# A change to a kernel

A Trainium2 kernel in raw Bass. Each change is traced through the code before it is run; then its result is given, and at the end why.

## The inputs

From the reference program:

~~~python
D_MODEL = 1024
BATCH = 1
SEQ = 256
DEPTH = 2
N_A_LAYERS = DEPTH // 2
N_B_LAYERS = DEPTH - N_A_LAYERS
CHUNK = 128
A_EXPAND = 2
A_WIDTH = A_EXPAND * D_MODEL
A_GROUPS = 16
A_GROUP_DIM = A_WIDTH // A_GROUPS
HEAD_DIM = 64
N_Q_HEADS = D_MODEL // HEAD_DIM
N_KV_HEADS = max(1, N_Q_HEADS // 8)
Q_PER_KV = N_Q_HEADS // N_KV_HEADS
B_WIDTH = N_Q_HEADS * HEAD_DIM
KV_WIDTH = N_KV_HEADS * HEAD_DIM
WINDOW = 128
ROPE_THETA = 10000.0
EPS = 1e-5
N_MIXERS = 2
N_RET_LAYERS = (DEPTH + 1) // 2
N_MLA_LAYERS = DEPTH // 2
DN_ALPHA = (2.0 * DEPTH) ** 0.25
DN_BETA = (8.0 * DEPTH) ** -0.25
LN_EPS = 1e-5
ROPE_BASE = 10000.0
RET_HEADS = 4
RET_DK = D_MODEL // RET_HEADS
RET_DV = 2 * RET_DK
RET_HK = RET_HEADS * RET_DK
RET_HV = RET_HEADS * RET_DV
RET_IN = 2 * RET_HK + 2 * RET_HV
RET_CHUNK = 128
MLA_HEADS = 8
MLA_NOPE = 128
MLA_ROPE = 64
MLA_VDIM = 128
MLA_Q_RANK = 384
MLA_KV_RANK = 256
MLA_IN = MLA_Q_RANK + MLA_KV_RANK + MLA_ROPE
MLA_QBLOCK = 128
PEER_HEADS = 8
def setup_inputs(seed=0):
    out = dict(first_inputs(seed))
    for name, value in second_inputs(seed + 1).items():
        if name != "x":
            out[name + "_2"] = value
    return out
def setup_inputs(seed=0):
    import zlib
    import numpy as np
    out = dict(_drawn_inputs(seed))
    spreads = {}
    factors = {'a_norm_g': 5.345,
     'a_ln_g': 8.0,
     'a_ln_b': 8.0,
     'a_bs': 8.0,
     'kv_norm_g': 8.0,
     'b_kv': 4.573,
     'b_norm_g': 8.0,
     'b_bq': 8.0,
     'b_sinks': 3.894,
     'ret_gn_g_2': 8.0,
     'ret_gn_b_2': 8.0,
     'mla_q_norm_2': 8.0,
     'mla_kv_norm_2': 8.0,
     'peer_u_2': 2.94}
    for name, (base, spread) in spreads.items():
        noise = np.random.default_rng([zlib.crc32(name.encode()), seed]).standard_normal(out[name].shape)
        drawn = base * np.exp(spread * noise) if base else spread * noise
        out[name] = __import__('jax').numpy.asarray(drawn.astype(out[name].dtype))
    for name, factor in factors.items():
        out[name] = (out[name] * factor).astype(out[name].dtype)
    return out
~~~

## The kernel

This version passes the check below. Parts that the changes do not touch are left out, as marked.

~~~python
from contextlib import ExitStack
import numpy as np
import concourse.bass as bass
from concourse import mybir
P = 128
T = 256
NB = T // P
D = 1024
DC = D // P
W_A = 2048
RING = 2
SPLIT = 4
# ... lines 13 to 52 left out
X_STAGES = [
# ... lines 54 to 71 left out
X0, _ = first_index(X_STAGES)
# ... lines 73 to 94 left out
def build(nc, h_kept, slabs, x_in, cols_in, rows_in, ws_in, keys_in, pos_row, pos_col, rope_in, diff_in, out):
# ... lines 96 to 99 left out
    with ctx:
# ... lines 101 to 103 left out
        def sem(name):
            if name not in made:
                made[name] = ctx.enter_context(nc.semaphore(name))
            return made[name]
# ... lines 108 to 113 left out
        ring = [sb(f"ring{i}", [P, 2048]) for i in range(RING)]
        w_hi = sb("w_hi", [P, SPLIT, 1024], f32r)
        w_lo = sb("w_lo", [P, SPLIT, 1024], f32r)
# ... lines 117 to 131 left out
        rstd = sb("rstd", [P, 8])
# ... lines 133 to 158 left out
        xs = area(0, NB, D)
# ... lines 160 to 251 left out
        def pair_taken(l, m):
            return sem(f"pair_taken{l}_{m % 2}"), m // 2
# ... lines 254 to 262 left out
        slab_loaded = [[sem(f"slab_loaded{i}_{half}") for half in range(2)] for i in range(RING)]
        hi_ready = sem("hi_ready")
        split_ready = sem("split_ready")
# ... lines 266 to 288 left out
        def x_read(eng, stage, i=None):
            tiles = range(max(0, XTILES[stage] - 4), XTILES[stage]) if i is None else [i]
# ... lines 291 to 308 left out
                    eng.wait_ge(g_free[s % 4], tiles_before(s) + 1)
        R_a = area(29440, 4, 320)
        probsT = {"b": [flat(B_pT0)[:, 512 * i:512 * (i + 1)] for i in range(4)]
                       + [flat(B_pT1)[:, 512 * i:512 * (i + 1)] for i in range(8)],
                  "m": [flat(M_pT)[:, 512 * i:512 * (i + 1)] for i in range(MLA_H)]}
        @block.sync
        def _(sp):
# ... lines 316 to 325 stand in the diff
                        sp.wait_ge(split_ready, it * (2 * RING) + (2 * (j - RING) + half + 1))
                        load(j, half, slabs[bass.ds(it * RING + j, 1)].rearrange("a p n -> (a p) n"))
            for s in range(N_SLABS // RING * RING, N_SLABS):
                for half in range(2):
                    sp.wait_ge(split_ready, 2 * (s - RING) + half + 1)
                    load(s % RING, half, slabs[s])
            for i in range(2 * NB):
                b, half = i // 2, slice(i % 2 * 512, (i % 2 + 1) * 512)
                sp.wait_ge(sem("h_ffn1"), i + 1)
                sp.dma_start(out[b * P:(b + 1) * P, half], h[:, b, half]).then_inc(sem("out_stored"), 16)
            sp.wait_ge(sem("out_stored"), 16 * 2 * NB)
        @block.tensor
        def _(pe):
# ... lines 339 to 346 left out
            def half_ready(s, r, half):
                pe.wait_ge(split_ready, r * 8 + (2 * s + half + 1))
# ... lines 349 to 358 left out
            def wide_half(stage, g, p, half, src, blocks, parts=range(2)):
                q = 2 * ((SLAB0[stage] + g * WIDE[stage] + p) % 2) + half
                for i in parts:
                    c = 4 * p + 2 * half + i
                    for b in blocks:
                        last = triple(G[wide_slab(stage, g, b) % 4][:, :],
                                      [x[:, c, b * P:(b + 1) * P] for x in src],
                                      [x[:, q, i * 512:(i + 1) * 512] for x in (w_hi, w_lo)],
                                      c == 0, c == 4 * WIDE[stage] - 1)
                return last
            def project_wide(stage, src, ready=None, first=0, needed=lambda p, half: 2 * p + half + 1, following=None):
                per, groups = WIDE[stage], SLABS[stage] // WIDE[stage]
                def inputs_ready(g, p, half):
                    half_ready(SLAB0[stage] + g * per + p, 0, half)
                    if ready is not None:
                        pe.wait_ge(ready, needed(p, half))
                for g in range(first, groups):
# ... lines 376 to 378 left out
                    for p in range(per - 2 if tail else per):
                        for half in range(2):
                            inputs_ready(g, p, half)
                            wide_half(stage, g, p, half, src, range(NB)).then_inc(half_done, 1)
                    if tail:
                        for p in (per - 2, per - 1):
                            for half in range(2):
                                inputs_ready(g, p, half)
                                last = wide_half(stage, g, p, half, src, [0])
                        last.then_inc(sem(f"front_{stage}"), 1)
                        for p, half in ((per - 2, 0), (per - 2, 1), (per - 1, 0)):
                            wide_half(stage, g, p, half, src, [1]).then_inc(half_done, 1)
# ... lines 391 to 397 stand in the diff
                    for n, (c, part) in enumerate(chunks[half]):
                        if c % 4 == 0:
                            pe.wait_ge(sem(rounded), 2 * b + c // 4 + 1)
                        nc.tensor.matmul(out, hi[:, c, :], w_hi[:, 2 * (s % 2) + half, part],
                                         start=first and half == 0 and n == 0, stop=False, skip_group_check=True)
                def rest_of_weights(half, stop=False):
                    q = half_ready(s, 0, half)
                    for c, part in chunks[half]:
                        nc.tensor.matmul(out, hi[:, c, :], w_lo[:, q, part], start=False,
                                         stop=stop and (c, part) == chunks[half][-1], skip_group_check=True)
                def rest_of_activations(half):
                    for c, part in chunks[half]:
                        if c % 4 == 0:
                            rest(2 * b + c // 4)
                        last = nc.tensor.matmul(out, lo[:, c, :], w_hi[:, 2 * (s % 2) + half, part], start=False,
                                                stop=final and c == DC - 1 and transposed is None, skip_group_check=True)
                    if b == 1:
                        last.then_inc(half_done, 1)
                if transposed is not None:
                    for half in range(2):
                        rounded_parts(half)
                    rest_of_weights(0)
                    for half in range(2):
                        rest_of_activations(half)
                    transposed(0)
                    rest_of_weights(1, final)
                    transposed(1)
# ... lines 425 to 434 stand in the diff
                    for half in range(2):
                        rounded_parts(half)
                        rest_of_weights(half)
                        rest_of_activations(half)
            def lead_wide(stage, src, transpose_second, rounded, rest, by_slab=False):
                for p, b in ((0, 0), (0, 1), (1, 0), (1, 1)) if by_slab else ((0, 0), (1, 0), (0, 1), (1, 1)):
                    if p == 0:
                        bank_free(wide_slab(stage, 0, b), 0)
                    chunks = [[(4 * p + 2 * half + i, slice(i * 512, (i + 1) * 512)) for i in range(2)] for half in range(2)]
# ... lines 444 to 450 stand in the diff
                bank = G[s % 4]
                for half in range(2):
                    if half and between is not None:
                        between()
                    q = half_ready(s, r, half)
                    kh = (k + 1) // 2
                    for i in range(kh if half == 0 else k - kh):
                        c = half * kh + i
                        for a in range(2):
                            act = [x[:, c, a * P:(a + 1) * P] if rows else x[:, c, :] for x in src]
                            w = [x[:, q, i * 256:(i + 1) * 256] if rows else x[:, q, i * 256 + a * P:i * 256 + (a + 1) * P]
                                 for x in (w_hi, w_lo)]
# ... lines 463 to 465 left out
            def lead_rows(stage, src, transpose_second, rounded, rest):
                for b in range(NB):
                    for s in (SLAB0[stage], SLAB0[stage] + 1):
                        if b == 0:
                            bank_free(s, 0)
                        chunks = [[(4 * half + i, slice(i * T, (i + 1) * T)) for i in range(4)] for half in range(2)]
                        lead_part(s, G[s % 4][:, b * T:(b + 1) * T], b, chunks, src, rounded, rest, b == 0, True,
                                  transposed=transpose_second if b == 0 and s > SLAB0[stage] else None)
            def project_merged(l, m):
# ... lines 475 to 481 left out
                for half in range(2):
                    q = half_ready(s, 0, half)
                    parts = [(4 * half + i, a, slice(i * 256 + a * P, i * 256 + (a + 1) * P)) for i in range(4) for a in range(2)]
                    for c, a, w in parts:
                        nc.tensor.matmul(GG[pair][:, a, :], w_hi[:, q, w], hT_both[:, c, :, :].rearrange("p s t -> p (s t)"),
                                         start=c == 0, stop=False, skip_group_check=True)
                    for c, a, w in parts:
                        last = nc.tensor.matmul(GG[pair][:, a, 0:T], w_lo[:, q, w], hT_hi[:, c, :], start=False,
                                                stop=c == DC - 1, skip_group_check=True)
                    last.then_inc(half_done, 1)
            def project(stage, src, k, rows, count=None):
                s0, n = SLAB0[stage], SLABS[stage] if count is None else count
                for j, r in rounds(n):
                    project_slab(s0 + j, r, src, k, rows)
            def project_rows(stage, src, k):
                project(stage, src, k, True)
            def project_cols(stage, src, k):
                project(stage, src, k, False)
# ... lines 500 to 504 left out
            def transpose_rows(stage, src, chunks=DC, tiles=None):
                for i in range(XTILES[stage]) if tiles is None else tiles:
                    tile = x_begin(stage, i)
                    for a in range(min(2, chunks - 2 * i)):
# ... lines 509 to 513 left out
            def transpose_block(stage, src, ready, b, halves=(0, 1)):
                for i in halves:
                    pe.wait_ge(sem(ready), 2 * b + i + 1)
                    tile = x_begin(stage, 2 * b + i)
                    for c in range(4):
                        o = (4 * i + c) * P
                        last = nc.tensor.transpose(tile[:, c * P:(c + 1) * P], src[:, b, o:o + P], ident[:, :])
                    last.then_inc(x_full, 1)
            def keep_busy(bank, n):
                for _ in range(n):
# ... lines 524 to 530 left out
            def release_used():
                for stage, i in used:
                    pe.wait_ge(x_full, X0[stage] + i + 1)
                    pe.sem_inc(half_done, 1)
                used.clear()
            def attention(name, scores, transposes, values, between=None):
                for kind, k in attention_order(name):
                    stage = f"{name}_{kind}{k}"
                    if kind == "t":
                        if between is not None:
                            between(k, 0)
# ... lines 542 to 559 left out
                    elif kind == "v":
                        last = values(k, tile)
                    else:
                        for to, src in transposes(k):
                            last = nc.tensor.transpose(tile[:, to:to + P], src, ident[:, :])
                    last.then_inc(x_full, 1)
                    if kind == "t":
                        release_used()
                        if between is not None:
                            between(k, 1)
            hT = (hT_hi, hT_lo)
            cT = (M_cTh, M_cTl)
            def busy_at_start(n):
# ... lines 573 to 581 stand in the diff
            project_cols("a_u", hT, DC)
            pe.wait_ge(sem("vn_ready"), 1)
            pe.wait_ge(sem("ws_masked"), 8)
            for i in range(8):
                if i == 4:
                    project_slab(SLAB0["a_g"], 0, hT, DC, False)
                tile = x_begin("a_sv", i)
# ... lines 589 to 594 left out
            for n in range(1, SLABS["a_g"]):
                project_slab(SLAB0["a_g"] + n, 0, hT, DC, False)
            project_wide("a_out", (A_yh, A_yl), sem("a_y_ready"),
                         following=lambda: transpose_block("b_tr", xs, "xs_b", 0))
            lead_wide("b_q", hT, lambda i: transpose_block("b_tr", xs, "xs_b", 1, [i]), "rounded_b_tr",
                      lambda i: pe.wait_ge(sem("b_rest"), i + 1))
            project_wide("b_q", hT, first=1)
            x_read(pe, "b_tr")
            project_rows("b_kv", (hKV_hi, hKV_lo), DC)
            project_slab(SLAB0["b_g"], 0, hT, DC, False)
            def gate_chunk(n):
# ... lines 606 to 610 left out
                for a in range(2):
                    last = triple(G[s % 4][:, a * T:(a + 1) * T],
                                  [x[:, q, (c % 4) * 256 + a * P:(c % 4) * 256 + (a + 1) * P] for x in (w_hi, w_lo)],
                                  [x[:, c, :] for x in hT], c == 0 and a == 0, c == DC - 1)
# ... lines 615 to 698 left out
            def experts(l):
# ... lines 700 to 799 left out
                pe.sem_inc(half_done, 1)
# ... lines 801 to 816 left out
            def keys_values(n, tile):
                q = 2 * (SLAB0[f"m_kv{n // 4}"] % 2) + n // 2 % 2
                for a in range(2):
                    part = tile[:, a * T:(a + 1) * T]
                    for c in range(2):
                        w0 = (2 * (n % 2) + c) * T
                        first, final = (a, c) == (0, 0), c == 1
# ... lines 824 to 852 left out
            for j in range(SLABS["m_q"]):
                for half in range(2):
# ... lines 855 to 862 left out
                    for c in range(3):
                        for a in range(2):
                            o = tile[:, a * T:(a + 1) * T]
                            if j == 0:
                                last = triple(o, [x[:, 2 + c, a * P:(a + 1) * P] for x in cT],
                                              [x[:, q, c * T:(c + 1) * T] for x in (w_hi, w_lo)],
                                              c == 0 and a == 0, c == 2)
                            else:
                                last = triple(o, [x[:, q, c * T + a * P:c * T + (a + 1) * P] for x in (w_hi, w_lo)],
# ... lines 872 to 919 left out
            experts(1)
        @block.scalar
        def _(act):
            def row(dst, name, loaded="rows_loaded", a=0, n=None):
                n = ROWN[name] if n is None else n
                src = rows_in[0:1, ROW0[name] + a:ROW0[name] + a + n]
                act.dma_start(dst, src.broadcast_to([P, n])).then_inc(sem(loaded), 16)
# ... lines 927 to 934 stand in the diff
            row(R_invf, "invf_row", "pos_loaded")
            def split_half(s, half, r=0):
                j = s % 2
                act.wait_ge(slab_loaded[j][half], r * 32 + 16 * (s // 2 + 1))
                n = 2 * s + half - SPLIT
                if n >= 0:
                    act.wait_ge(half_done, r * 8 + (n + 1))
                n = columns_of(s)
                nc.scalar.activation(w_hi[:, 2 * j + half, 0:n], ring[j][:, half * 1024:half * 1024 + n],
                                     ACT.Copy).then_inc(hi_ready, 1)
            def split(s, r=0):
                for half in range(2):
                    split_half(s, half, r)
            def slabs_of(stage, first=0, count=None):
                count = SLABS[stage] if count is None else count
                s0 = SLAB0[stage] + first
                if count % 4 or count < 8:
                    for j in range(count):
                        yield j, first + j
                        if s0 + j + RING < N_SLABS:
                            split(s0 + j + RING)
                else:
                    with act.Fori(0, count // 4) as it:
                        for j in range(4):
                            yield j, it * 4 + (first + j)
                            split(s0 + j + RING, it)
            def only_split(stage, first=0, count=None):
                for _ in slabs_of(stage, first, count):
                    pass
            def root(name, n):
                act.wait_ge(sem(f"var_{name}"), 1)
                nc.scalar.activation(rstd[:, 0:n], rstd[:, 0:n], ACT.Sqrt).then_inc(sem(f"std_{name}"), 1)
            def root_block(name, b):
                act.wait_ge(sem(f"var_{name}"), b + 1)
                nc.scalar.activation(rstd[:, b:b + 1], rstd[:, b:b + 1], ACT.Sqrt).then_inc(sem(f"std_{name}"), 1)
# ... lines 970 to 972 left out
            def round_tile(stage, to, n, g=None, done=None, after=None):
                b, i = n // 2, n % 2
                tile, _ = x_tile(act, stage, n)
                if after is not None:
                    act.wait_ge(sem(after), n + 1)
                if g is None:
                    last = nc.scalar.activation(to[:, 4 * i:4 * i + 4, b * P:(b + 1) * P],
                                                tile[:, :].rearrange("p (c t) -> p c t", c=4), ACT.Copy)
                else:
                    for c in range(4):
                        last = nc.scalar.activation(to[:, 4 * i + c, b * P:(b + 1) * P], tile[:, c * P:(c + 1) * P],
                                                    ACT.Copy, scale=col(g, 4 * i + c))
# ... lines 985 to 1004 left out
            def round_T(stage, to, scale=None, tiles=4):
                for i in range(tiles):
                    tile, _ = x_tile(act, stage, i)
                    for dst, g in zip(to, scale or [None]):
# ... lines 1009 to 1011 left out
                        for a in range(min(2, dst.shape[1] - 2 * i)):
                            last = nc.scalar.activation(dst[:, 2 * i + a, :], tile[:, a * T:(a + 1) * T], ACT.Copy,
                                                        scale=col(g, 2 * i + a))
                    last.then_inc(sem(f"rounded_{stage}"), 1)
            def take_T(stage, dst, tiles=(0, 2)):
                for i in tiles:
                    tile, free = x_tile(act, stage, i)
                    nc.scalar.activation(flat(dst[:, 2 * i:2 * i + 2, :]), tile[:, :], ACT.Copy).then_inc(free, 1)
            def take_cols(stage, dst, func=ACT.Copy, every=1, first=0, count=None):
# ... lines 1021 to 1024 left out
            def take_wide(stage, dst, blocks, then={}, done=None):
                def take(g, b):
                    tile, free = w_tile(act, stage, g, b)
                    nc.scalar.activation(dst[:, b, g * 512:(g + 1) * 512], tile[:, :], ACT.Copy
                                         ).then_inc(sem(done) if done else free, 1)
                for j in range(SLABS[stage]):
                    if j % 2:
                        take(j // 2, 0)
                    elif j and 1 in blocks:
                        take(j // 2 - 1, 1)
                    if SLAB0[stage] + j + RING < N_SLABS:
                        split(SLAB0[stage] + j + RING)
# ... lines 1037 to 1040 left out
            def take_rows(stage, dst, every=1):
                for j, n in slabs_of(stage):
                    if j % every == 0:
                        tile, free = g_tile(act, stage, j, n)
                        nc.scalar.activation(dst[:, :, at(n, 256)], tile[:, :].rearrange("p (b n) -> p b n", b=NB),
                                             ACT.Copy).then_inc(free, 1)
            def attention(name, sinks, scale, round_to=None, then={}):
                for kind, k in attention_order(name):
                    stage = f"{name}_{kind}{k}"
                    if kind == "s":
# ... lines 1051 to 1056 left out
                        for u in range(n):
                            keys = s.shape[2]
                            last = nc.scalar.activation(s[:, u, :], tile[:, u * keys:(u + 1) * keys], ACT.Exp,
                                                        bias=negm[:, row + u:row + u + 1], scale=scale,
                                                        accum_out=rsum[:, row + u:row + u + 1])
                        last.then_inc(free, 1)
                    elif kind == "t":
                        tile, free = x_tile(act, stage, 0)
                        nc.scalar.activation(probsT[name][k], tile[:, :], ACT.Copy).then_inc(free, 1)
                    elif kind == "v" and round_to is not None:
                        tile, _ = x_tile(act, stage, 0)
                        nc.scalar.activation(flat(round_to[:, 2 * k:2 * k + 2, :]), tile[:, :], ACT.Copy
                                             ).then_inc(sem(f"rounded_{name}"), 1)
                    if (kind, k) in then:
                        then[kind, k]()
            root_block("a", 0)
# ... lines 1073 to 1087 stand in the diff
                act.wait_ge(sem("angles"), 1)
                nc.scalar.activation(sinT, R_a[:, 2, 0:T], ACT.Sin)
                nc.scalar.activation(cosT, R_a[:, 3, 0:T], ACT.Sin)
                nc.scalar.activation(rope_row[:, :, 1, :], R_a[:, 2, T:].rearrange("p (b f) -> p b f", b=NB), ACT.Sin)
                nc.scalar.activation(rope_row[:, :, 0, :], R_a[:, 3, T:].rearrange("p (b f) -> p b f", b=NB),
                                     ACT.Sin).then_inc(sem("rotary_ready"), 1)
            def decay_logs():
# ... lines 1095 to 1117 left out
            for i in range(8):
                s = SLAB0["a_g"] + i
                act.wait_ge(half_done, 2 * (s + 1))
                nc.scalar.activation(G[s % 4][:, :], G[s % 4][:, :], ACT.Silu).then_inc(sem("a_silu"), 1)
                if i < 7:
                    split(s + RING)
                act.wait_ge(sem("a_times"), i + 1)
                nc.scalar.activation(flat(A_yh[:, 2 * i:2 * i + 2, :]), G[s % 4][:, :], ACT.Copy
                                     ).then_inc(sem("a_rounded"), 1)
            split(SLAB0["a_g"] + 7 + RING)
            def keep_residual(b, g):
                s = wide_slab("a_out", g, b)
                act.wait_ge(sem("xs_b"), 2 * b + g + 1)
                nc.scalar.activation(h[:, b, g * 512:(g + 1) * 512], G[s % 4][:, :], ACT.Copy).then_inc(g_free[s % 4], 1)
# ... lines 1132 to 1139 left out
            split_half(SLAB0["b_q"] + RING, 0)
            round_tile("b_tr", hKV_hi, 0, "kv_g", "rounded_kv", "b_rest")
            split_half(SLAB0["b_q"] + RING, 1)
            round_tile("b_tr", hKV_hi, 1, "kv_g", "rounded_kv", "b_rest")
            split_half(SLAB0["b_q"] + 1 + RING, 0)
# ... lines 1145 to 1153 left out
            nc.scalar.activation(flat(B_kTo)[64:128, :], tile[64:128, :], ACT.Copy).then_inc(free, 1)
# ... lines 1155 to 1183 left out
            for i in range(8):
                tile, free = x_tile(act, "r_y", i)
                nc.scalar.activation(R_y[:, i % 2, (i // 2) * RET_DV:(i // 2 + 1) * RET_DV], tile[:, :],
                                     ACT.Copy).then_inc(free, 1)
# ... lines 1188 to 1197 left out
            def experts(l):
# ... lines 1199 to 1204 left out
                def take_query_columns():
                    for i in range(2):
                        tile, free = x_tile(act, f"p_qt{l}", i)
                        nc.scalar.activation(flat(K_q[:, 2 * i:2 * i + 2, :]), tile[:, :], ACT.Copy).then_inc(free, 1)
# ... lines 1209 to 1214 left out
                def copy_part(m):
# ... lines 1216 to 1218 left out
                    nc.scalar.activation(addend[:, :, :], parts_of(m)[1], ACT.Copy).then_inc(sem(f"part_copied{l}"), 1)
                for n in range(8):
# ... lines 1221 to 1226 left out
                    elif n < 2:
# ... lines 1228 to 1231 left out
                        act.sem_inc(free, 1)
                    else:
                        nc.scalar.activation(flat(K_q)[:, at(n, 512)], tile[:, :], ACT.Copy).then_inc(free, 1)
# ... lines 1235 to 1269 left out
                def hot1(x):
# ... lines 1271 to 1279 left out
                    nc.scalar.activation(hot[:, x % 3, :, :], hot[:, x % 3, :, :], ACT.Relu, bias=1.0,
                                         scale=-1.0).then_inc(sem(f"hot1_{l}"), 1)
# ... lines 1282 to 1300 left out
                for n in range(GATED + SPAN, 64):
                    if n == 63:
                        act.wait_ge(half_done, 2 * SLAB0[f"v{l}"] - 1)
                        x_read(act, f"p_w{l}")
                        for j in range(4):
                            nc.scalar.activation(hT_hi[:, j, :], big[:, at(j, T)], ACT.Copy).then_inc(sem(f"gated_hi{l}"), 1)
# ... lines 1307 to 1322 left out
            def round_latents(stage, i, chunks):
                tile, _ = x_tile(act, stage, i)
# ... lines 1325 to 1327 left out
            def latent_norm(name, r, a, z):
                act.wait_ge(sem(f"var_{name}"), 1)
                nc.scalar.activation(rstd[:, r:r + NB], rstd[:, r:r + NB], ACT.Sqrt).then_inc(sem(f"std_{name}"), 1)
# ... lines 1331 to 1334 left out
            def take_keys_values(stage, i, n):
                tile, free = x_tile(act, stage, i)
                if n % 2 == 0:
                    nc.scalar.activation(flat(M_kn[:, n:n + 2, :]), tile[:, :], ACT.Copy).then_inc(free, 1)
                else:
                    nc.scalar.activation(M_v[:, :, (n - 1) * P:(n + 1) * P], tile[:, :].rearrange("p (b n) -> p b n", b=NB),
                                         ACT.Copy).then_inc(free, 1)
# ... lines 1342 to 1344 left out
            for n in range(3):
                tile, free = g_tile(act, "m_in", n, n)
                nc.scalar.activation(M_c[:, :, at(n, 256)], tile[:, :].rearrange("p (b n) -> p b n", b=NB),
                                     ACT.Copy).then_inc(free, 1)
# ... lines 1349 to 1367 left out
            nc.scalar.activation(M_krTo[64:128, :], tile[64:128, 0:T], ACT.Copy).then_inc(free, 1)
            for i in range(4):
                tile, free = x_tile(act, "m_qo" if i == 3 else "m_qn", i % 3)
                nc.scalar.activation(flat(M_qn)[:, 512 * i:512 * (i + 1)], tile[:, :], ACT.Copy).then_inc(free, 1)
# ... lines 1372 to 1384 left out
        def _(dve):
# ... lines 1386 to 1391 left out
            def stats(name, rows, centered, gathered=None, middle=None):
# ... lines 1393 to 1407 left out
                if centered:
                    V.tensor_scalar(rstd[:, 0:n], mv[:, 0:n, 1], EPS, None, ALU.add).then_inc(sem(f"var_{name}"), 1)
# ... lines 1410 to 1430 left out
            def norm_block(name, tiles, w, b, between=None):
# ... lines 1432 to 1439 left out
                for g, (tile, free) in enumerate(tiles):
# ... lines 1441 to 1443 left out
                    dve.sem_inc(free, 1)
# ... lines 1445 to 1447 left out
            def rest_tile(stage, hi, lo, n, g=None, rounded=None, done=None):
                b, i = n // 2, n % 2
                tile, free = x_tile(dve, stage, n)
                dve.wait_ge(sem(rounded or f"rounded_{stage}"), n + 1)
                if g is None:
                    last = V.tensor_tensor(lo[:, 4 * i:4 * i + 4, b * P:(b + 1) * P],
                                           tile[:, :].rearrange("p (c t) -> p c t", c=4),
                                           hi[:, 4 * i:4 * i + 4, b * P:(b + 1) * P], ALU.subtract)
                else:
                    for c in range(4):
                        last = V.scalar_tensor_tensor(lo[:, 4 * i + c, b * P:(b + 1) * P], tile[:, c * P:(c + 1) * P],
                                                      col(g, 4 * i + c), hi[:, 4 * i + c, b * P:(b + 1) * P],
                                                      ALU.mult, ALU.subtract)
                last.then_inc(sem(done) if done else free, 1)
# ... lines 1462 to 1474 left out
            def split(hi, lo, x):
                link(V.tensor_copy(hi, x))
                return V.tensor_tensor(lo, x, hi, ALU.subtract)
# ... lines 1478 to 1481 left out
            def rotate(x, n, table, tmp, done):
# ... lines 1483 to 1491 left out
                V.tensor_tensor(x1, t[0], t[1], ALU.subtract)
                V.tensor_tensor(x2, t[2], t[3], ALU.add).then_inc(done, 1)
            def rotate_bank(x, n, table, tmp, outs, done):
# ... lines 1495 to 1503 left out
                for y in outs:
                    V.tensor_tensor(y[:, :, :, 0:32], x1, t[0], ALU.subtract)
                    last = V.tensor_tensor(y[:, :, :, 32:64], x2, t[1], ALU.add)
                last.then_inc(done, 1)
            def rest_half(s, half):
                dve.wait_ge(hi_ready, 2 * s + half + 1)
                V.tensor_tensor(w_lo[:, 2 * (s % 2) + half, :], ring[s % 2][:, half * 1024:(half + 1) * 1024],
                                w_hi[:, 2 * (s % 2) + half, :], ALU.subtract).then_inc(split_ready, 1)
            def attention(name, sinks, scale, prepare, take_values, taken_at, then={}, taken_ahead={}):
                def maximum(k):
# ... lines 1514 to 1516 left out
                    if sinks:
                        head = row % 16
                        sink = B_sink[:, head:head + s.shape[1]]
                        link(V.scalar_tensor_tensor(mx[:, m], mx[:, m], scale, sink, ALU.mult, ALU.max))
                        V.tensor_tensor(esink[:, m], sink, mx[:, m], ALU.subtract)
                    V.tensor_scalar(negm[:, m], mx[:, m], -1.0 if sinks else -scale, None, ALU.mult
# ... lines 1523 to 1535 left out
                for k in range(UNITS[name]):
                    normalize(k)
                    for i in taken_ahead[k] if k in taken_ahead else []:
                        take_values(i)
                    if k + 2 < UNITS[name]:
                        maximum(k + 2)
                    if k in then:
                        then[k]()
                    for i in taken_at[k] if k in taken_at else []:
# ... lines 1545 to 1552 stand in the diff
                if b == 1:
# ... lines 1554 to 1565 stand in the diff
                V.tensor_copy(R_a[:, 1, 0:T], pos_i[:, :])
                link(V.tensor_copy(mx[:, 0:NB], posc_i[:, :]))
                V.tensor_scalar(R_a[:, 0, 0:T], R_a[:, 1, 0:T], col("invf", 0), None, ALU.mult)
                for b in range(NB):
                    last = V.tensor_scalar(R_a[:, 0, T + 32 * b:T + 32 * b + 32], R_invf, mx[:, b:b + 1], None, ALU.mult)
                link(last)
                link(V.tensor_scalar(R_a[:, 1, :], R_a[:, 0, :], 1.0 / (2 * np.pi), 12582912.0, ALU.mult, ALU.add))
                link(V.tensor_scalar(R_a[:, 1, :], R_a[:, 1, :], 12582912.0, None, ALU.subtract))
            def angles_within_pi():
                src = 0
                for part in (6.28125, 0.0019350051879882812, 3.019916050561733e-07):
                    link(V.scalar_tensor_tensor(R_a[:, 2, :], R_a[:, 1, :], -part, R_a[:, src, :], ALU.mult, ALU.add))
                    src = 2
# ... lines 1579 to 1607 left out
            for b in range(NB):
                parts = [slice(q * 1024, (q + 1) * 1024) for q in range(2)]
                banks = [XX[q][:, :, :].rearrange("p a n -> p (a n)") for q in range(2)]
                for part, bank in zip(parts, banks):
                    last = V.tensor_scalar(bank, A_v[:, b, part], mv[:, b, 0:1], rstd[:, b:b + 1], ALU.subtract, ALU.mult)
# ... lines 1613 to 1629 left out
            for i in range(8):
# ... lines 1631 to 1638 left out
                dve.sem_inc(g_free[s % 4], 1)
# ... lines 1640 to 1646 left out
            def normed(tiles, b):
                for g, (tile, _) in enumerate(tiles):
                    V.tensor_scalar(half_row(xs, b, g), tile, rstd[:, b:b + 1], None, ALU.mult).then_inc(sem("xs_b"), 1)
# ... lines 1650 to 1664 left out
            for i in range(4):
# ... lines 1666 to 1672 left out
                dve.sem_inc(free, 1)
# ... lines 1674 to 1682 left out
            dve.sem_inc(free, 1)
            take_T("b_qtr", B_qT)
            def b_unit(k):
                n = units["b"][k][0].shape[1]
                tile, _ = x_tile(dve, f"b_s{k}", 0)
# ... lines 1688 to 1698 left out
            dve.wait_ge(split_ready, 2 * (SLAB0["b_g"] + 3))
# ... lines 1700 to 1703 left out
            def final_norm(tiles, b):
                inverse_root("fin", b)
                for g, (tile, free) in enumerate(tiles):
# ... lines 1707 to 1709 left out
                    dve.sem_inc(free, 1)
# ... lines 1711 to 1720 left out
            def r_v_rest(i):
# ... lines 1722 to 1725 left out
                V.tensor_tensor(R_vl[:, b, part], tile[:, :], R_vh[:, b, part], ALU.subtract).then_inc(free, 1)
# ... lines 1727 to 1734 left out
            for i in range(8):
# ... lines 1736 to 1741 left out
                dve.sem_inc(free, 1)
            dve.sem_inc(sem("r_qk_ready"), 8)
            def r_s_rest(i):
                tile, free = x_tile(dve, "r_s", i)
                dve.wait_ge(sem("rounded_r_s"), i + 1)
                V.tensor_tensor(flat(R_sl[:, i, :, :]), tile[:, :], flat(R_sh[:, i, :, :]), ALU.subtract).then_inc(free, 1)
# ... lines 1748 to 1760 left out
            V.tensor_scalar(rstd[:, 0:8], mv[:, 0:8, 1], EPS, None, ALU.add).then_inc(sem("var_gn"), 1)
# ... lines 1762 to 1766 left out
            def r_rest(i):
# ... lines 1768 to 1772 left out
                dve.sem_inc(x_free[x % 4], 1)
# ... lines 1774 to 1807 left out
            def experts(l):
                rest_block(f"p_tr{l}", *hT, 1)
                V.memset(big[:, GATED * 512:22528], 1.0).then_inc(sem(f"ungated{l}"), 1)
                def sum_parts(m):
# ... lines 1812 to 1815 left out
                    if m < QUERIES:
                        dve.wait_ge(sem(f"summed{l}"), m + 1)
                        dve.sem_inc(pair_taken(l, m)[0], 1)
# ... lines 1819 to 1886 left out
                for b in range(NB):
# ... lines 1888 to 1891 left out
                    V.scalar_tensor_tensor(lo, gate, GATE_UNIT, hi, ALU.mult, ALU.subtract).then_inc(free, 1)
# ... lines 1893 to 1959 left out
                def gated(j, key):
# ... lines 1961 to 1963 left out
                    V.tensor_tensor(hT_lo[:, j, :], x, hT_hi[:, j, :], ALU.subtract).then_inc(sem(f"gated_split{l}"), 1)
                def rest_of_weights(j, it):
                    slot = (s0 + j // 2) % RING
                    dve.wait_ge(hi_ready, it * 4 + (2 * s0 + j + 1))
                    V.tensor_tensor(w_lo[:, 2 * slot + j % 2, :], ring[slot][:, (j % 2) * 1024:(j % 2 + 1) * 1024],
                                    w_hi[:, 2 * slot + j % 2, :], ALU.subtract).then_inc(split_ready, 1)
                dve.wait_ge(split_ready, 2 * (s0 + RING))
# ... lines 1971 to 1991 left out
            def latent_variance(name, r, a, z, slabs):
# ... lines 1993 to 2008 left out
                V.reciprocal(rstd[:, r:r + NB], rstd[:, r:r + NB]).then_inc(sem(f"inverse_{name}"), 1)
# ... lines 2010 to 2027 left out
            for i in range(2):
# ... lines 2029 to 2032 left out
                dve.sem_inc(free, 1)
            take_T("m_qrt", M_qrT, (0,))
            def m_rest(i):
# ... lines 2036 to 2038 left out
                V.tensor_tensor(flat(M_oTl[:, two, :]), tile[:, :], flat(M_oTh[:, two, :]), ALU.subtract).then_inc(free, 1)
            def m_unit(k):
                tile, _ = x_tile(dve, f"m_s{k}", 0)
# ... lines 2042 to 2045 left out
            for b in range(NB):
                norm_block("mix1", [first[b], add_part("m_out", ALPHA, 1, b)], lnw, b,
                           (lambda: rest_block("p_tr1", *hT, 0)) if b else None)
            experts(1)
        @block.gpsimd
        def _(pool):
# ... lines 2052 to 2056 left out
            Q = nc.gpsimd
            link(Q.memset(ident[:, :], 0.0))
            Q.affine_select(out=ident[:, :], in_=ident[:, :], compare_op=ALU.not_equal, fill=1.0, base=0,
                            pattern=[[-1, P]], channel_multiplier=1).then_inc(sem("ident_ready"), 1)
            link(Q.iota(iota_i[:, :], pattern=[[1, P]], base=0, channel_multiplier=0))
            Q.tensor_copy(iota[:, :], iota_i[:, :]).then_inc(sem("ident_ready"), 1)
            def split(first, last):
                def one(s, r):
                    j, n = s % 2, columns_of(s)
                    for half in range(2):
                        pool.wait_ge(hi_ready, r * 8 + (2 * s + half + 1))
                        Q.tensor_tensor(w_lo[:, 2 * j + half, 0:n], ring[j][:, half * 1024:half * 1024 + n],
                                        w_hi[:, 2 * j + half, 0:n], ALU.subtract).then_inc(split_ready, 1)
                n = (last - first) // 4
                if n > 1:
                    with pool.Fori(0, n) as it:
                        for j in range(4):
                            one(first + j, it)
# ... lines 2075 to 2081 stand in the diff
                two = A_ws[:, 2 * q:2 * q + 2, :]
                Q.affine_select(out=two, in_=two, compare_op=ALU.is_ge, fill=0.0, base=0,
                                pattern=[[0, 2], [1, P]], channel_multiplier=-1).then_inc(sem("ws_masked"), 1)
            link(Q.memset(B_mask, 0.0))
            link(Q.affine_select(out=B_mask, in_=B_mask, compare_op=ALU.is_ge, fill=NEG, base=-1,
                                 pattern=[[1, T]], channel_multiplier=-1))
            link(Q.affine_select(out=B_mask, in_=B_mask, compare_op=ALU.is_ge, fill=NEG, base=P,
                                 pattern=[[-1, T]], channel_multiplier=1))
            Q.tensor_copy(ident_r[:, :], ident[:, :])
            Q.tensor_copy(B_mask_r, B_mask).then_inc(sem("b_mask_ready"), 1)
            pool.wait_ge(sem("b_mask_ready"), 1)
            split(16, SLAB0["b_q"] + RING)
            pool.wait_ge(half_done, 2 * SLAB0["b_q"])
            pool.wait_ge(split_ready, 2 * (SLAB0["b_q"] + RING))
            for i, (a, part) in enumerate(((B_kTe, slice(64, P)), (B_kTo, slice(0, 64)), (B_vz, slice(0, P)))):
                Q.memset(flat(a)[part, :], 0.0).then_inc(sem("pads_zero"), 1)
                pool.wait_ge(sem("pads_zero"), i + 1)
            split(SLAB0["b_q"] + RING, SLAB0["b_g"] + 3)
            pool.wait_ge(split_ready, 2 * (SLAB0["b_out"] + RING))
            split(SLAB0["b_out"] + RING, SLAB0["v0"] + RING)
            pool.wait_ge(split_ready, 2 * SLAB0["m_in"])
            split(SLAB0["m_in"], SLAB0["m_in"] + RING)
            pool.wait_ge(half_done, 2 * SLAB0["m_in"])
            pool.wait_ge(split_ready, 2 * (SLAB0["m_in"] + RING))
            for i, (a, part) in enumerate(((M_krTe, slice(64, P)), (M_krTo, slice(0, 64)))):
                Q.memset(a[part, :], 0.0).then_inc(sem("pads_zero"), 1)
                pool.wait_ge(sem("pads_zero"), i + 4)
            split(SLAB0["m_in"] + RING, SLAB0["m_q"] + SLABS["m_q"])
            split(SLAB0["m_q"] + SLABS["m_q"], SLAB0["v1"] + RING)
def kernel(**inputs):
# ... lines 2112 to 2115 left out
    def halves(s):
        n, _, k, width = s.shape
# ... lines 2118 to 2122 left out
    def slabs_of(w):
        k, n = w.shape
        chunks = min(DC, k // P)
        s = w.reshape(k // (P * chunks), chunks, P, n // 256, 256).transpose(3, 0, 2, 1, 4)
        return halves(s.reshape(-1, P, chunks, 256))
# ... lines 2128 to 2161 left out
    slabs = np.empty((N_SLABS, P, 2048), f32)
# ... lines 2163 to 2213 left out
~~~

## The check

Each version is built for the chip and then run in the instruction-level simulator with its race detector on. The run must end, and the outputs must be finite and agree with the reference within bounds. A version can fail by a data race, a semaphore race, a deadlock, NaN or inf, wrong values, a read of memory that it has not written, or a refusal by the build. The simulator fills memory that was never written with NaN and refuses most reads of bytes that still belong to an earlier tile.

## Change 1, to the kernel above

~~~diff
--- before.py
+++ after.py
@@ -316,10 +316,12 @@
             def load(slot, half, slab):
                 cols1024 = slice(half * 1024, (half + 1) * 1024)
                 sp.dma_start(ring[slot][:, cols1024], slab[:, cols1024]).then_inc(slab_loaded[slot][half], 16)
-            sp.dma_start(h[:, 0, :], x_in[0:P, :]).then_inc(sem("x_loaded0"), 16)
-            for s in range(RING):
-                for half in range(2):
-                    load(s, half, slabs[s])
+            sp.dma_start(h[:, 0, 0:512], x_in[0:P, 0:512]).then_inc(sem("x_loaded0_0"), 16)
+            load(0, 0, slabs[0])
+            sp.dma_start(h[:, 1, 0:512], x_in[P:T, 0:512]).then_inc(sem("x_loaded1_0"), 16)
+            load(0, 1, slabs[0])
+            for half in range(2):
+                load(1, half, slabs[1])
             with sp.Fori(1, N_SLABS // RING) as it:
                 for j in range(RING):
                     for half in range(2):
@@ -391,7 +393,7 @@
                         wide_half(stage, g, per - 1, 1, src, [1], [0])
                         following()
                         wide_half(stage, g, per - 1, 1, src, [1], [1]).then_inc(half_done, 1)
-            def lead_part(s, out, b, chunks, src, rounded, rest, first, final, between=None, transposed=None):
+            def lead_part(s, out, b, chunks, src, rounded, rest, first, final, between=None, transposed=None, by_kind=False):
                 hi, lo = [x[:, :, b * P:(b + 1) * P] for x in src]
                 def rounded_parts(half):
                     pe.wait_ge(hi_ready, 2 * s + half + 1)
@@ -425,10 +427,19 @@
                 elif b == 0:
                     for half in range(2):
                         rounded_parts(half)
+                    rest_of_weights(0)
+                    if between is None:
+                        rest_of_weights(1)
+                    for half in range(2):
+                        rest_of_activations(half)
+                    if between is not None:
+                        between()
+                        rest_of_weights(1)
+                elif by_kind:
+                    for half in range(2):
+                        rounded_parts(half)
                     for half in range(2):
                         rest_of_weights(half)
-                        if half == 0 and between is not None:
-                            between()
                     for half in range(2):
                         rest_of_activations(half)
                 else:
@@ -444,7 +455,8 @@
                     lead_part(SLAB0[stage] + p, G[wide_slab(stage, 0, b) % 4][:, :], b, chunks, src, rounded, rest,
                               p == 0, p == 1, (lambda: [transpose_second(i) for i in range(2)])
                               if by_slab and (p, b) == (0, 0) else None,
-                              ((lambda i: None) if by_slab else transpose_second) if (p, b) == (1, 0) else None)
+                              ((lambda i: None) if by_slab else transpose_second) if (p, b) == (1, 0) else None,
+                              by_slab and (p, b) == (0, 1))
             def project_slab(s, r, src, k, rows, between=None):
                 hi, lo = src
                 bank_free(s, r)
@@ -573,9 +585,9 @@
                 for _ in range(n):
                     nc.tensor.matmul(X[(X0["a_tr"] + 2) % 4][:, 0:P], ident[:, :], ident[:, :], start=True, stop=True)
             pe.wait_ge(sem("ident_ready"), 2)
-            busy_at_start(22)
+            busy_at_start(15)
             transpose_block("a_tr", xs, "xs_a", 0)
-            busy_at_start(4)
+            busy_at_start(2)
             lead_wide("a_v", hT, lambda i: transpose_block("a_tr", xs, "xs_a", 1, [i]), "rounded_a_tr",
                       lambda i: x_read(pe, "a_tr", i), True)
             project_wide("a_v", hT, first=1)
@@ -927,8 +939,9 @@
             def norm_weights(name, to):
                 row(to[:, 0, :], name, "lnw_loaded", 0, D)
                 row(to[:, 1, :], name, "lnw_loaded", D, D)
-            act.dma_start(h[:, 1, :], x_in[P:T, :]).then_inc(sem("x_loaded1"), 16)
+            act.dma_start(h[:, 0, 512:D], x_in[0:P, 512:D]).then_inc(sem("x_loaded0_1"), 16)
             act.dma_start(cols[:, :], cols_in).then_inc(sem("cols_loaded"), 16)
+            act.dma_start(h[:, 1, 512:D], x_in[P:T, 512:D]).then_inc(sem("x_loaded1_1"), 16)
             act.dma_start(pos_i, pos_row.broadcast_to([P, T])).then_inc(sem("pos_loaded"), 16)
             act.dma_start(posc_i, pos_col).then_inc(sem("pos_loaded"), 16)
             row(R_decay, "decay", "pos_loaded")
@@ -1073,15 +1086,11 @@
             split_half(0, 0)
             act.wait_ge(sem("cols_loaded"), 16)
             round_tile("a_tr", hT_hi, 0, "a_g")
+            split_half(0, 1)
             root_block("a", 1)
-            split_half(0, 1)
-            act.wait_ge(sem("a_scale"), 1)
-            for g in range(2):
-                nc.scalar.activation(xs[:, 1, g * 512:(g + 1) * 512], h[:, 1, g * 512:(g + 1) * 512], ACT.Copy,
-                                     scale=rstd[:, 1:2]).then_inc(sem("xs_a"), 1)
             round_tile("a_tr", hT_hi, 1, "a_g")
+            split_half(1, 0)
             round_tile("a_tr", hT_hi, 2, "a_g")
-            split_half(1, 0)
             round_tile("a_tr", hT_hi, 3, "a_g")
             split_half(1, 1)
             def rotary_tables():
@@ -1545,8 +1554,8 @@
                         take_values(i)
             hT = (hT_hi, hT_lo)
             for b in range(NB):
-                dve.wait_ge(sem(f"x_loaded{b}"), 16)
                 for g in range(2):
+                    dve.wait_ge(sem(f"x_loaded{b}_{g}"), 16)
                     last = V.bn_stats(st[:, 2 * b + g, :], h[:, b, g * 512:(g + 1) * 512])
                 link(last)
                 variance("a", b, False)
@@ -1554,12 +1563,11 @@
                     dve.wait_ge(sem("cols_loaded"), 16)
                     rest_tile("a_tr", *hT, 0, "a_g")
                 inverse_root("a", b)
-                if b == 1:
-                    dve.sem_inc(sem("a_scale"), 1)
-                    rest_tile("a_tr", *hT, 1, "a_g")
-                for g in range(2 if b == 0 else 0):
+                for g in range(2):
                     V.tensor_scalar(half_row(xs, b, g), half_row(h, b, g), rstd[:, b:b + 1], None,
                                     ALU.mult).then_inc(sem("xs_a"), 1)
+            rest_half(0, 1)
+            rest_tile("a_tr", *hT, 1, "a_g")
             rest_block("a_tr", *hT, 1, "a_g")
             def turns_of_angles():
                 dve.wait_ge(sem("pos_loaded"), 16 * 4)
@@ -2075,7 +2083,10 @@
                     first += 4 * n
                 for s in range(first, last):
                     one(s, 0)
-            split(0, 8)
+            pool.wait_ge(hi_ready, 1)
+            Q.tensor_tensor(w_lo[:, 0, :], ring[0][:, 0:1024], w_hi[:, 0, :], ALU.subtract).then_inc(split_ready, 1)
+            pool.wait_ge(split_ready, 2)
+            split(1, 8)
             pool.wait_ge(sem("ws_loaded"), 16)
             for q in range(8):
                 split(8 + q, 9 + q)
~~~

### Trace

1. The hunks, in order.
   - SP: the x load for block 0 is cut to columns 0:512 (`x_loaded0_0`), block 1 columns 0:512 go to SP (`x_loaded1_0`), and both are interleaved with the loads of slabs 0 and 1.
   - PE `lead_part`: gains a `by_kind` argument.
   - PE `lead_part`, b == 0: now runs weights(0), both activations, `between()`, weights(1). A new `by_kind` branch runs both weights, then both activations.
   - PE `lead_wide`: passes `by_kind` for (p, b) = (0, 1) when `by_slab`.
   - PE start: `busy_at_start` 22 to 15 and 4 to 2.
   - ACT: loads columns 512:D of both blocks (`x_loaded0_1`, `x_loaded1_1`) around the `cols` load.
   - ACT: drops its scaling of xs block 1 and its `a_scale` wait, and reorders `split_half`, `root_block` and `round_tile`.
   - DVE: waits per half of x, scales both blocks, and adds `rest_half(0, 1)`, which touches w_lo[:, 1], ring[0] columns 1024:2048 and `split_ready`.
   - Pool: `split(0, 8)` becomes one operation for w_lo[:, 0], a wait for `split_ready` 2, then `split(1, 8)`.

2. The x loads. The four destinations are h[:, 0, 0:512], h[:, 0, 512:D], h[:, 1, 0:512] and h[:, 1, 512:D]. Each has its own semaphore raised by 16. DVE waits `x_loaded{b}_{g}` at 16 just before `bn_stats` reads h[:, b, g * 512:(g + 1) * 512], so each wait covers exactly its bytes. The scaling comes later on DVE and reads halves already waited for. None of these four semaphores has two DMAs in flight. Any other use of `x_loaded0` in the omitted lines cannot be judged.

3. xs block 1. Formerly ACT raised `xs_a` for counts 3 and 4 after `a_scale`. Now DVE raises it for b = 0, g = 0, 1, then b = 1, g = 0, 1, giving counts 1, 2, 3, 4 from one engine. PE's `transpose_block` waits `2 * b + i + 1`, the same counts. The `a_scale` increment and its wait both go. The scale is rstd[:, b:b + 1] after `inverse_root("a", b)`, on the engine that used it for block 0. This closes.

4. Could the new order deadlock? ACT runs `root_block("a", 0)`, `split_half(0, 0)`, round 0, `split_half(0, 1)`, `root_block("a", 1)`, round 1. The first four halves have n = 2s + half - 4 < 0, so they wait only for loads. DVE raises `var_a` for block 1, then runs `rest_tile` 0, which waits for round 0; ACT does that before it needs `var_a` 2. DVE then scales block 1 and calls `rest_half(0, 1)`, waiting for `hi_ready` 2 from `split_half(0, 1)`, which is before `root_block("a", 1)`. PE's first part needs `x_read` of tile 0, released by `rest_tile` 0, then `between()` needs `xs_a` 3 and 4, raised before `rest_half`. ACT's round 2 needs tile 2 from `between()`, and nothing before `between()` needs round 2. No cycle.

5. The PE reorder. For (0, 0): half 0 has c = 0, 1 and half 1 has c = 2, 3. `first and half == 0 and n == 0` still sets start on the first matmul only. All four chunks get hi·hi, hi·w_lo and lo·w_hi once each. `rest_of_weights(1)` comes last, after `half_ready` 2. Stop flags are False there. For (0, 1), `by_kind` gives the same products, and `half_done` is raised by `rest_of_activations(0)` and then (1). At the first raise the reads of w_lo[:, 0] and w_lo[:, 1] have already been issued. The skill page on TensorE says matmuls start and complete in program order, so releasing the half there is sound. The sums are complete.

6. `split_ready`. Counts name halves: `half_ready(0, 0, 0)` waits `r * 8 + (2 * s + half + 1)` = 1 and means w_lo[:, 0] is written; half 1 waits 2. Before, Pool alone made these: half 0 gave 1, half 1 gave 2. Now Pool gives one increment after `pool.wait_ge(hi_ready, 1)`, and DVE gives one after `dve.wait_ge(hi_ready, 2 * s + half + 1)` = 2. Pool then waits for 2, so counts 3 onward follow both. Are the first two ordered between themselves?

7. Search for an order from Pool's increment to DVE's.
   - `rest_half` waits only for `hi_ready`. That is raised by ACT's `split_half`, whose only waits here are `slab_loaded`.
   - Before it, DVE waits for x loads, the `a` statistics handshakes with ACT, cols, tile 0 and `rounded_a_tr` 1. Tile 0 comes from PE's `transpose_block`, before PE's first `half_ready`. PE waited for Pool's `ident_ready`, but those increments precede Pool's subtraction in program order and say nothing about its end.
   - ACT rounds tile 0 without waiting for `split_ready`.
   No printed wait makes DVE see Pool's first increment. The converse is also absent: Pool's first operation waits only for `hi_ready` 1.

8. Which waits can go wrong? PE's wait for 1 in `rest_of_weights(0)` can be met by DVE's increment while Pool is still writing w_lo[:, 0], which PE then reads. SP's loop at it = 1, j = 0, half = 0 waits 1 * 4 + (2 * (0 - 2) + 0 + 1) = 1 and then reloads ring[0] columns 0:1024, which Pool's subtraction reads. Both waits at 1 need Pool's increment specifically and accept DVE's. In likely timing Pool finishes first, because `hi_ready` 1 comes well before DVE finishes block 1, so the numbers would probably come out right. That is duration, not an order.

9. Is the rest of the handover sound? The wait for 2 needs both increments whichever lands first, so PE's `rest_of_weights(1)` is covered. Pool's `pool.wait_ge(split_ready, 2)` makes its slab 1 increments 3 and 4 follow DVE's. `split(1, 8)` has n = 7 // 4 = 1, so there is no Fori: slabs 1 to 7 run with r = 0 and give counts up to 16 as before. Other printed handovers, such as `dve.wait_ge(split_ready, 2 * (SLAB0["b_g"] + 3))` and `pool.wait_ge(split_ready, 2 * (SLAB0["b_out"] + RING))`, put the incoming engine behind the outgoing count. The new DVE call has no such wait for 1.

10. Other matters. The DVE operands of `rest_half(0, 1)` are all SBUF, full partitions and 1024 wide, as that helper already writes them. ring[0] half 1 is held until `split_ready` 2, so its own read is protected. Fewer warming matmuls change only timing.

11. Weighing. Loads, scaling, matmul sums and progress all close. The fault is that the first two `split_ready` increments come from two unordered engines, while PE and SP wait for 1. It is present in the dependency structure on every schedule. The memory conflicts on w_lo[:, 0] and ring[0] follow from that ambiguous wait and appear only if DVE gets ahead. The forecast is therefore a semaphore race, with a data race as the second possibility.

Verdict before the run: it fails with a semaphore race (chance of passing: 8 in 100).

### Result

The version failed with a semaphore race.

~~~text
SemaphoreRace: DVE (I-15265) increments semaphore 105:split_ready from 1 to 2 and is not ordered after SP (I-19698)'s wait for it >= 1, which can be met by Pool (I-19386) (incremented it to 1) and also by this update: on hardware the wait may pass after either.
~~~

## Trying a fix

Steps 6 to 8 found this fault. DVE (I-15265) is the increment from `rest_half(0, 1)`, Pool (I-19386) the one for `w_lo[:, 0, :]`, and SP (I-19698) the wait for 1 on `split_ready`. A repair can put DVE's increment after Pool's.

~~~diff
--- before.py
+++ after.py
@@ -1567,4 +1567,5 @@
                     V.tensor_scalar(half_row(xs, b, g), half_row(h, b, g), rstd[:, b:b + 1], None,
                                     ALU.mult).then_inc(sem("xs_a"), 1)
+            dve.wait_ge(split_ready, 1)
             rest_half(0, 1)
             rest_tile("a_tr", *hT, 1, "a_g")
~~~

Before DVE's own increment only Pool's first can satisfy the new wait, so count 1 always names `w_lo[:, 0, :]` and count 2 the DVE half. Pool's later counts already follow its wait for 2. The wait closes no cycle: Pool needs only `hi_ready` 1, raised by `split_half(0, 0)` before ACT needs anything from the second block. What remains is a second fault hidden by the first, such as a use of an old load semaphore in left-out lines, which seems unlikely. Chance of passing: 90 in 100.

The patched version passed the check.

The run confirms that the order from Pool's first increment to DVE's is what the check lacked; the patched version was not run on a chip. The patch cures the fault. It gives up DVE's freedom to run `rest_half(0, 1)` before Pool's subtraction into `w_lo[:, 0, :]`. A semaphore of its own for DVE's half would keep that freedom, but the waits on `split_ready` in PE, SP, Pool and DVE would need recounting.

## Why change 1 failed

For a wait for at least a count, an increment that it did not count is safe when ordered after the wait, or after the increments that it counted. This rule comes from the tools' source. Before the change one engine, Pool, made both increments in order through `split(0, 8)`.

A chip could be harmed if DVE got ahead: SP could overwrite ring[0] under Pool's read, or PE could read an unwritten w_lo[:, 0] (not run). The Trainium skill's architecture overview says engines run in parallel and synchronize only through semaphores.

The trace in hindsight. The forecast was right, and steps 7 and 8 decided it: no order between the two increments, and waits for 1 that accept either.

One step is false. Step 1 says b == 0 "now runs weights(0), both activations, `between()`, weights(1)". That holds only with `between` given; when it is None, as in `lead_rows`, `rest_of_weights(1)` runs before the activations. Step 5 then checked only the first form. All products are still formed once, and the patched version keeps this code.

Step 7 rested partly on left-out lines (`variance`, `inverse_root`, `x_tile`); the message confirms its finding. Step 8's "In likely timing Pool finishes first" was a guess; the order in the checked run, Pool first and DVE second, agrees. The pass of the patched version settles for the check the doubts in steps 2 to 5 about loads, scaling, progress and sums, with all hunks run together and none alone.

To carry over. When one engine's share of a counted handover is moved to another engine, check, wherever a consumer waits for an intermediate value, that each increment which that wait does not count is ordered after the increments that it counts, or after the wait itself; waiting only for the common input does not order the two increments.
